# A change to a kernel

A Trainium2 kernel in Tile. Each change is traced through the code before it is run; then its result is given, and at the end why.

## The inputs

From the reference program:

~~~python
D_MODEL = 1024
BATCH = 1
SEQ = 1024
DEPTH = 1
D_MIX = D_MODEL
D_GM = D_MIX // 4
D_RG = D_MIX // 2
D_FT = D_MIX - D_GM - D_RG
GM_HEADS = 4
GM_HEAD_DIM = D_GM // GM_HEADS
GM_CHUNK = 128
RG_HEADS = 8
RG_HEAD_DIM = D_RG // RG_HEADS
RG_CONV = 4
RG_CONV_LEFT = 2
RG_C = 8.0
FT_GROUPS = 4
FT_GROUP_DIM = D_FT // FT_GROUPS
D_FF = 4 * D_MODEL
D_IN = 2 * D_GM + 2 * D_RG + D_FT
SPLITS = (D_GM, 2 * D_GM, 2 * D_GM + D_RG, 2 * D_GM + 2 * D_RG)
EPS = 1e-6
kernel_name = "hybrid_gmlp_rglru_fnet_encoder"
_drawn_inputs = setup_inputs
def setup_inputs(seed: int = 0) -> dict:
    key = jax.random.key(seed)
    ks = jax.random.split(key, 26)
    f32 = jnp.float32
    def nrm(k, shape, scale):
        return jax.random.normal(k, shape, f32) * scale
    def gain(k, shape):
        return 1.0 + 0.05 * jax.random.normal(k, shape, f32)
    u = jax.random.uniform(ks[17], (DEPTH, 2, RG_HEADS, RG_HEAD_DIM), f32, minval=0.9, maxval=0.999)
    a_base = u ** (1.0 / RG_C)
    rg_lam = jnp.log(a_base) - jnp.log1p(-a_base)
    return {
        "x": nrm(ks[0], (BATCH, SEQ, D_MODEL), 1.0),
        "c": nrm(ks[1], (BATCH, D_MODEL), 1.0),
        "w_ada": nrm(ks[2], (DEPTH, D_MODEL, 6 * D_MODEL), 0.5 * D_MODEL ** -0.5),
        "b_ada": nrm(ks[3], (DEPTH, 6 * D_MODEL), 0.01),
        "g_pre_mix": gain(ks[4], (DEPTH, D_MODEL)),
        "g_post_mix": gain(ks[5], (DEPTH, D_MODEL)),
        "w_in": nrm(ks[6], (DEPTH, D_MODEL, D_IN), D_MODEL ** -0.5),
        "gm_ln_g": gain(ks[7], (DEPTH, D_GM)),
        "gm_ln_b": nrm(ks[8], (DEPTH, D_GM), 0.01),
        "gm_w_s": nrm(ks[9], (DEPTH, GM_HEADS, GM_CHUNK, GM_CHUNK), GM_CHUNK ** -0.5),
        "gm_b_s": gain(ks[10], (DEPTH, GM_HEADS, GM_CHUNK)),
        "rg_conv_w": nrm(ks[11], (DEPTH, RG_CONV, D_RG), RG_CONV ** -0.5),
        "rg_conv_b": nrm(ks[12], (DEPTH, D_RG), 0.01),
        "rg_w_a": nrm(ks[13], (DEPTH, 2, RG_HEADS, RG_HEAD_DIM, RG_HEAD_DIM), RG_HEAD_DIM ** -0.5),
        "rg_b_a": nrm(ks[14], (DEPTH, 2, RG_HEADS, RG_HEAD_DIM), 0.01),
        "rg_w_x": nrm(ks[15], (DEPTH, 2, RG_HEADS, RG_HEAD_DIM, RG_HEAD_DIM), RG_HEAD_DIM ** -0.5),
        "rg_b_x": nrm(ks[16], (DEPTH, 2, RG_HEADS, RG_HEAD_DIM), 0.01),
        "rg_lam": rg_lam,
        "ft_w": nrm(ks[18], (DEPTH, FT_GROUPS, FT_GROUP_DIM, FT_GROUP_DIM), FT_GROUP_DIM ** -0.5),
        "ft_b": nrm(ks[19], (DEPTH, FT_GROUPS, FT_GROUP_DIM), 0.01),
        "g_mix_out": gain(ks[20], (DEPTH, D_MIX)),
        "w_out": nrm(ks[21], (DEPTH, D_MIX, D_MODEL), D_MIX ** -0.5),
        "g_pre_ff": gain(ks[22], (DEPTH, D_MODEL)),
        "g_post_ff": gain(ks[23], (DEPTH, D_MODEL)),
        "w_ff1": nrm(ks[24], (DEPTH, D_MODEL, D_FF), D_MODEL ** -0.5),
        "w_ff2": nrm(ks[25], (DEPTH, D_FF, D_MODEL), D_FF ** -0.5),
    }
def setup_inputs(seed=0):
    import zlib
    import numpy as np
    out = dict(_drawn_inputs(seed))
    spreads = {}
    factors = {'b_ada': 3.545,
     'g_pre_mix': 3.517,
     'g_post_mix': 3.531,
     'gm_ln_g': 33.548,
     'gm_ln_b': 64.0,
     'gm_b_s': 33.654,
     'rg_conv_b': 8.0,
     'rg_b_a': 64.0,
     'rg_b_x': 63.607,
     'ft_b': 39.466,
     'g_mix_out': 3.935,
     'g_pre_ff': 3.621,
     'g_post_ff': 3.984}
    for name, (base, spread) in spreads.items():
        noise = np.random.default_rng([zlib.crc32(name.encode()), seed]).standard_normal(out[name].shape)
        drawn = base * np.exp(spread * noise) if base else spread * noise
        out[name] = __import__('jax').numpy.asarray(drawn.astype(out[name].dtype))
    for name, factor in factors.items():
        out[name] = (out[name] * factor).astype(out[name].dtype)
    return out
~~~

## The kernel

This version passes the check below. Parts that the changes do not touch are left out, as marked.

~~~python
from contextlib import nullcontext
import concourse.bass as bass
import concourse.tile as tile
from concourse import mybir
from concourse._compat import with_exitstack
F32 = mybir.dt.float32
F32R = mybir.dt.float32r
AF = mybir.ActivationFunctionType
ALU = mybir.AluOpType
PSUM = bass.MemoryType.PSUM
MUL, ADD, SUB = ALU.mult, ALU.add, ALU.subtract
D = 1024
S = 1024
DFF = 4096
NK = 8
EPS = 1e-6
HALF = ((0, 512), (512, 1024))
PV = {}
_n = 0
for _name, _w in (("b_ada", 48), ("g_pre_mix", 8), ("g_post_mix", 8), ("g_pre_ff", 8), ("g_post_ff", 8),
                  ("g_mix_out", 8), ("conv_w", 16), ("conv_b", 4), ("b_a", 8), ("b_x", 8), ("lam", 8),
                  ("ft_b", 2), ("ln_g", 2), ("ln_b", 2)):
    PV[_name] = (_n, _w)
    _n += _w
NPV = _n
@with_exitstack
def trunk(ctx, tc, xT, c, pv, ident, w_ada, w_k, w_in, w_v, gates, k1, k2, k3, gmft, w_out, w_ff1, w_ff2, out):
    nc = tc.nc
    const = ctx.enter_context(tc.tile_pool(name="const", bufs=1))
    pool = ctx.enter_context(tc.tile_pool(name="pool", bufs=20))
    psum = ctx.enter_context(tc.tile_pool(name="psum", bufs=8, space=PSUM))
    dram = ctx.enter_context(tc.tile_pool(name="dram", bufs=1, space=bass.MemoryType.DRAM))
    V, A, G, T = nc.vector, nc.scalar, nc.gpsimd, nc.tensor
    def tt(name, dt=F32, n=1024):
        return pool.tile([128, n], dt, tag="t", name=name)
    def th(name, dt=F32, n=512):
        return pool.tile([128, n], dt, tag="h", name=name, bufs=7)
    def pb(name="pb"):
        return psum.tile([128, 512], F32, tag="b", name=name)
    def pa(name="pa"):
        return [pb(name), pb(name)]
    def act2(out, ps, func, **kw):
        for h, (a, b) in enumerate(HALF):
            A.activation(out=out[:, a:b], in_=ps[h], func=func, **kw)
    def ctile(name, n, dt=F32, bufs=1):
        return const.tile([128, n], dt, name=name, tag=name, bufs=bufs)
    pvt = ctile("pvt", NPV)
    idt = ctile("idt", 128)
    ones = ctile("ones", 128)
    eps = ctile("eps", 1)
    mod = ctile("mod", 48)
    ab = ctile("ab", 56)
    sp = ctile("sp", 64)
    HL = const.tile([128, 8, 2, 1024], F32R, name="HL", tag="HL")
    big = const.tile([128, 8, 1024], F32, name="big", tag="big")
    x1d = dram.tile([8, 128, 1024], F32, name="x1d", tag="x1d")
    a1, b1, a2, b2, g1, g2, bp1 = (ab[:, i * 8:i * 8 + 8] for i in range(7))
    def col(name, i, n=1):
        a = PV[name][0] + i
        return pvt[:, a:a + n]
    clock = [0.0]
    tasks = []
    busy = [False]
    class Task:
        def __init__(self, gen, delay):
            self.gen, self.at, self.done = gen, clock[0] + delay, False
            tasks.append(self)
        def step(self):
            busy[0] = True
            try:
                self.at = clock[0] + (next(self.gen) or 0.0)
            except StopIteration:
                self.done = True
                tasks.remove(self)
            busy[0] = False
    def spawn(gen, delay=0.0):
        return Task(gen, delay)
    def pump():
        if busy[0]:
            return
        n = 0
        while n < 64:
            due = [t for t in tasks if t.at <= clock[0]]
            if not due:
                return
            min(due, key=lambda t: t.at).step()
            n += 1
    def join(*ts):
        for t in ts:
            while not t.done:
                t.step()
    pe = [None]
    def behind():
        return tc.issue_after(pe[0]) if pe[0] is not None else nullcontext()
    def mm(o, w, x, start, stop, more=False):
        pe[0] = T.matmul(o, w, x, start=start, stop=stop, skip_group_check=more).ins
        n = 1
        for d in o.shape[1:]:
            n *= d
        clock[0] += n / 2400.0 * (4 if w.dtype == F32 else 1)
    def mm3(outs, wh, wl, xs, start, stop, more=False):
        n = len(outs)
        for i in range(n):
            mm(outs[i], wh, xs[i][0], start, False, more)
        for i in range(n):
            mm(outs[i], wh, xs[i][1], False, False, more)
        for i in range(n):
            mm(outs[i], wl, xs[i][0], False, stop, more)
        pump()
    def load(src, n=1024, name="raw", tag="r"):
        r = pool.tile([128, n], F32, tag=tag, name=name, bufs={"r": 4}.get(tag))
        nc.sync.dma_start(out=r, in_=src)
        return r
    def split(src, n=1024, hi=None, lo=None, eng=None):
        hi = tt("hi", F32R, n) if hi is None else hi
        lo = tt("lo", F32R, n) if lo is None else lo
        A.copy(hi, src)
        (eng or V).tensor_tensor(out=lo, in0=src, in1=hi, op=SUB)
        return hi, lo
    wlist = []
    for m in (0, 1, 4, 5):
        wlist.append((("in", m), w_in[m], G))
    for i in range(2):
        wlist.append((("v", i), w_v[i], G))
    for m in (6, 7):
        wlist.append((("in", m), w_in[m], G))
    KO = (6, 7, 0, 1, 2, 3, 4, 5)
    for k in KO:
        wlist.append((("out", k), w_out[k], G))
    for f in range(4):
        wlist.append((("1", f), w_ff1[f], V))
    for b in (0, 1):
        for f in (2 * b, 2 * b + 1):
            wlist.append((("2", f), w_ff2[f], V))
    for f in (30, 31):
        wlist.append((("2", f), w_ff2[f], V))
    windex = {key: i for i, (key, _, _) in enumerate(wlist)}
    wtile, wpos = {}, [0]
    def prep_to(i):
        while wpos[0] <= min(i, len(wlist) - 1):
            key, src, eng = wlist[wpos[0]]
            wtile[key] = split(load(src, tag="r"), eng=eng)
            wpos[0] += 1
    def want(key, ahead=2):
        prep_to(windex[key] + ahead)
        return wtile[key]
    def hx(k, a, b):
        return HL[:, k, 0, a:b], HL[:, k, 1, a:b]
    def rstd(ss, n, dst, w=512):
        c = w // 128
        with behind():
            for i in range(c):
                mm(dst[:, i:i + 1], ss[:, i * 128:(i + 1) * 128], ones[:, 0:1], True, True)
        sd = ctile("sd", 8, bufs=4)
        dg = ctile("dg", 512)
        A.activation(out=sd[:, 0:c], in_=dst[:, 0:c], func=AF.Sqrt, scale=1.0 / n, bias=eps)
        V.reciprocal(sd[:, 4:4 + c], sd[:, 0:c])
        V.tensor_tensor(out=dg[:, 0:w].rearrange("p (i j) -> p i j", i=c),
                        in0=idt.unsqueeze(1).to_broadcast([128, c, 128]),
                        in1=sd[:, 4:4 + c].unsqueeze(2).to_broadcast([128, c, 128]), op=MUL)
        yield 2.6
        with behind():
            mm(dst[:, 0:w], ones, dg[:, 0:w], True, True)
    def run(gen):
        for _ in gen:
            pass
    nc.sync.dma_start(out=pvt, in_=pv)
    cond = tt("cond")
    nc.sync.dma_start(out=cond, in_=c)
    G.memset(ones, 1.0)
    G.memset(eps, EPS)
    def load_x(hh, m):
        a, b = HALF[hh]
        nc.sync.dma_start(out=big[:, m:m + 2, a:b], in_=xT[m:m + 2, :, a:b].rearrange("m p s -> p m s"))
    for m in range(0, 8, 2):
        load_x(0, m)
        if m == 0:
            nc.sync.dma_start(out=idt, in_=ident)
    sg = tt("sg")
    A.activation(out=sg, in_=cond, func=AF.Tanh, scale=0.5)
    V.tensor_scalar(out=sg, in0=sg, scalar1=1.0, scalar2=0.5, op0=ADD, op1=MUL)
    V.tensor_tensor(out=cond, in0=cond, in1=sg, op=MUL)
    def xsum(hh, m, ss, eng):
        a, b = HALF[hh]
        for k in (m, m + 1):
            if k == 0:
                A.activation(out=ss, in_=big[:, k, a:b], func=AF.Square)
                continue
            sq = th("sq")
            A.activation(out=sq, in_=big[:, k, a:b], func=AF.Square)
            eng.tensor_tensor(out=ss, in0=ss, in1=sq, op=ADD)
    wr, ar, wka, wkb = {}, {}, {}, {}
    def stage_load(k):
        wr[k] = load(w_k[k], 768, "wkr", "r")
        ar[k] = (load(w_ada[8 + k], tag="t"), load(w_ada[k], tag="t"))
    def stage_mod(k):
        r1, r0 = ar.pop(k)
        G.tensor_tensor(out=r0, in0=r0, in1=cond, op=MUL)
        V.scalar_tensor_tensor(out=r1, in0=r1, scalar=1.0, in1=cond, op0=MUL, op1=MUL,
                               accum_out=mod[:, 8 + k:9 + k])
        V.scalar_tensor_tensor(out=a1[:, k:k + 1], in0=mod[:, 8 + k:9 + k], scalar=bp1[:, k:k + 1],
                               in1=col("g_pre_mix", k), op0=ADD, op1=MUL)
        raw = wr.pop(k)
        if k % 2 == 0:
            wka[k // 2] = tt("wka", F32R)
        wa, wb = wka[k // 2], tt("wkb", F32R)
        o = (k % 2) * 512
        split(raw[:, 0:256], 256, wa[:, o:o + 256], wa[:, o + 256:o + 512])
        split(raw[:, 256:768], 512, wb[:, 0:512], wb[:, 512:1024])
        wkb[k] = wb
        A.activation(out=r0, in_=r0, func=AF.Copy, accum_out=mod[:, k:k + 1])
        V.tensor_scalar(out=b1[:, k:k + 1], in0=mod[:, k:k + 1], scalar1=col("b_ada", k), scalar2=None, op0=ADD)
    def stage_h(k, hh, rx):
        a, b = HALF[hh]
        xk = big[:, k, a:b]
        V.scalar_tensor_tensor(out=xk, in0=xk, scalar=a1[:, k:k + 1], in1=rx[hh], op0=MUL, op1=MUL)
        A.activation(out=HL[:, k, 0, a:b], in_=xk, func=AF.Identity, bias=b1[:, k:k + 1])
        V.scalar_tensor_tensor(out=HL[:, k, 1, a:b], in0=xk, scalar=b1[:, k:k + 1], in1=HL[:, k, 0, a:b],
                               op0=ADD, op1=SUB)
    def kw(k, m):
        if m < 2:
            o = (k % 2) * 512 + m * 128
            return wka[k // 2][:, o:o + 128], wka[k // 2][:, o + 256:o + 384]
        o = (m - 2) * 128
        return wkb[k][:, o:o + 128], wkb[k][:, o + 512:o + 640]
    def stage_mm(k, hh, ps, ms):
        for m in ms:
            mm3([ps[m]], *kw(k, m), [hx(k, *HALF[hh])], k == 0, k == 7)
    rx = pa("rx")
    ss0 = th("ss")
    for m in range(0, 8, 2):
        xsum(0, m, ss0, V)
    stage_load(0)
    stage_load(1)
    V.tensor_scalar(out=bp1, in0=col("b_ada", 8, 8), scalar1=1.0, scalar2=None, op0=ADD)
    run(rstd(ss0, D, rx[0]))
    stage_mod(0)
    stage_h(0, 0, rx)
    stage_load(2)
    stage_mod(1)
    ss1 = th("ss")
    ps = [pb("zk%d" % i) for i in range(6)]
    def evac_z(m, ps, hh, eng):
        a, b = HALF[hh]
        src = ps[m]
        if eng is A:
            A.copy(big[:, 2 + m, a:b], src)
        else:
            V.tensor_copy(big[:, 2 + m, a:b], src)
    for k in range(8):
        stage_mm(k, 0, ps, range(6))
# ... lines 252 to 261 left out
        if k == 6:
            run(rstd(ss1, D, rx[1]))
    def consts():
        lam = col("lam", 0, 8)
        V.tensor_scalar(out=s0, in0=lam, scalar1=-1.0, scalar2=None, op0=MUL)
        V.tensor_tensor(out=s1, in0=lam, in1=s0, op=ALU.max)
        A.activation(out=s2, in_=s1, func=AF.Exp, scale=-1.0)
        V.tensor_scalar(out=s1, in0=s2, scalar1=2.0, scalar2=None, op0=ADD)
        V.reciprocal(s1, s1)
        V.tensor_tensor(out=s1, in0=s1, in1=s2, op=MUL)
        V.tensor_tensor(out=s2, in0=s1, in1=s1, op=MUL)
        V.tensor_scalar(out=s3, in0=s2, scalar1=2.0 / 19, scalar2=2.0 / 17, op0=MUL, op1=ADD)
        for q in (15, 13, 11, 9, 7, 5, 3, 1):
            V.tensor_tensor(out=s3, in0=s3, in1=s2, op=MUL)
            V.tensor_scalar(out=s3, in0=s3, scalar1=2.0 / q, scalar2=None, op0=ADD)
        V.tensor_tensor(out=s3, in0=s3, in1=s1, op=MUL)
        V.tensor_scalar(out=s0, in0=s0, scalar1=0.0, scalar2=None, op0=ALU.max)
        V.tensor_tensor(out=s3, in0=s3, in1=s0, op=ADD)
        V.tensor_scalar(out=m4, in0=s3, scalar1=-4.0, scalar2=None, op0=MUL)
        V.tensor_scalar(out=p2, in0=s3, scalar1=2.0, scalar2=None, op0=MUL)
        V.tensor_scalar(out=bah, in0=col("b_a", 0, 8), scalar1=0.5, scalar2=None, op0=MUL)
        V.tensor_scalar(out=bxh, in0=col("b_x", 0, 8), scalar1=0.5, scalar2=None, op0=MUL)
# ... lines 284 to 301 left out
    def ada(blk):
        r = load(w_ada[blk], tag="r")
        V.scalar_tensor_tensor(out=r, in0=r, scalar=1.0, in1=cond, op0=MUL, op1=MUL,
                               accum_out=mod[:, blk:blk + 1])
    def vec(dst, blk, gname, one):
        V.tensor_tensor(out=dst, in0=mod[:, blk:blk + 8], in1=col("b_ada", blk, 8), op=ADD)
        if one:
            V.tensor_scalar(out=dst, in0=dst, scalar1=1.0, scalar2=None, op0=ADD)
        if gname:
            V.tensor_tensor(out=dst, in0=dst, in1=col(gname, 0, 8), op=MUL)
    def ada_all():
        for blk in range(16, 48):
            ada(blk)
            yield 2.6
        vec(g1, 16, "g_post_mix", False)
        vec(b2, 24, None, False)
        vec(a2, 32, "g_pre_ff", True)
        vec(g2, 40, "g_post_ff", False)
    def z_mm(m, halves=(0, 1), p=None, ahead=2):
        wh, wl = want(("in", m), ahead)
        p = pa("z") if p is None else p
        for k in range(8):
            cs = slice(k * 128, k * 128 + 128)
            mm3([p[h] for h in halves], wh[:, cs], wl[:, cs],
                [hx(k, *HALF[h]) for h in halves], k == 0, k == 7)
        return p
    xr_t, xs_t = {}, {}
    def conv(t):
        z = big[:, 2 + t, :]
        xr = tt("xr")
        V.tensor_scalar(out=xr, in0=z, scalar1=col("conv_w", 8 + t), scalar2=col("conv_b", t), op0=MUL, op1=ADD)
        for k, (o0, o1, i0, i1) in ((0, (2, 1024, 0, 1022)), (1, (1, 1024, 0, 1023)), (3, (0, 1023, 1, 1024))):
            V.scalar_tensor_tensor(out=xr[:, o0:o1], in0=z[:, i0:i1], scalar=col("conv_w", k * 4 + t),
                                   in1=xr[:, o0:o1], op0=MUL, op1=ADD)
            yield 0.9
        xr_t[t] = xr
        xs_t[t] = split(xr)
    gs_t = {}
    def gate_w(t):
        gr = load(gates[t], 512, "graw")
        gs = tt("gs", F32R)
        split(gr, 512, gs[:, 0:512], gs[:, 512:1024])
        gs_t[t] = gs
    def rg(t):
        gs = gs_t.pop(t)
        xh, xl = xs_t.pop(t)
# ... lines 348 to 387 left out
        G.tensor_tensor(out=st[0][1], in0=st[0][1], in1=st[1][1], op=ADD)
# ... lines 389 to 405 left out
    def ysplit(k, hh):
        a, b = HALF[hh]
        split(big[:, k, a:b], 512, HL[:, k, 0, a:b], HL[:, k, 1, a:b])
# ... lines 409 to 425 left out
    def ft_fold(t):
        z = big[:, 6 + t, :]
        P = tt("pq")
        G.tensor_copy(P[:, 0:513:512], z[:, 0:513:512])
        G.tensor_tensor(out=P[:, 1:512], in0=z[:, 1:512], in1=z[:, 1023:512:-1], op=ADD)
        G.tensor_tensor(out=P[:, 513:1024], in0=z[:, 1:512], in1=z[:, 1023:512:-1], op=SUB)
        q = P[:, 512:1024]
        F = tt("fo")
        G.tensor_tensor(out=F[:, 0:256], in0=P[:, 0:256], in1=P[:, 512:256:-1], op=ADD)
        G.tensor_tensor(out=F[:, 256:512], in0=P[:, 0:256], in1=P[:, 512:256:-1], op=SUB)
        G.memset(F[:, 512:513], 0.0)
        G.tensor_tensor(out=F[:, 513:768], in0=q[:, 1:256], in1=q[:, 511:256:-1], op=SUB)
        G.tensor_tensor(out=F[:, 768:1023], in0=q[:, 1:256], in1=q[:, 511:256:-1], op=ADD)
# ... lines 439 to 443 left out
    def ft_g():
        gt = th("ftg")
        p = pb("gp")
        for t in range(2):
            for i in range(2):
                o = (t * 2 + i) * 128
                mm(p[:, o:o + 128], kt[2][:, 514 + i * 128:642 + i * 128], gm[:, 768 + t * 128:896 + t * 128],
                   True, True)
        A.copy(gt, p)
        return gt
    def ft_a(t, F, ex, gt):
        p = pa("fa")
        for j in range(8):
            o = (t * 2 + j // 4) * 128
            mm(p[j // 4][:, (j % 4) * 128:(j % 4) * 128 + 128], F[:, j * 128:j * 128 + 128], gt[:, o:o + 128], True, True)
            pump()
        q = pb("fx")
        mm(q[:, 0:128], ex, gt[:, t * 256:t * 256 + 128], True, True)
        at, ax = tt("at"), th("ax", F32, 128)
        act2(at, p, AF.Copy)
        A.copy(ax, q[:, 0:128])
        return at, ax
# ... lines 466 to 473 left out
        for dst, pairs in ((Es, ((ba[4], sinE[0]), (ba[5], sinE[1]))),
                           (Ec, ((ba[0], cosE[0]), (ba[1], cosE[1]), (ax, cosE[2]))),
                           (Os, ((ba[6], sinO[0]), (ba[7], sinO[1]))),
                           (Oc, ((ba[2], cosO[0]), (ba[3], cosO[1])))):
# ... lines 478 to 486 left out
        V.scalar_tensor_tensor(out=y[:, 0:513:2], in0=Ec, scalar=b, in1=Es, op0=ADD, op1=SUB)
        V.scalar_tensor_tensor(out=y[:, 514:1024:2], in0=Ec[:, 255:0:-1], scalar=b, in1=Es[:, 255:0:-1], op0=ADD, op1=ADD)
        V.scalar_tensor_tensor(out=y[:, 1:512:2], in0=Oc, scalar=b, in1=Os, op0=ADD, op1=SUB)
        V.scalar_tensor_tensor(out=y[:, 513:1024:2], in0=Oc[:, ::-1], scalar=b, in1=Os[:, ::-1], op0=ADD, op1=ADD)
    def rg_all():
        for t in range(4):
            if t + 1 < 4:
                gate_w(t + 1)
                nxt = conv(t + 1)
            else:
                nxt = iter(())
            for w in rg(t):
                yield w
                next(nxt, None)
            for w in nxt:
                yield w
# ... lines 503 to 519 left out
    F = [ft_fold(t) for t in range(2)]
    for t in range(1):
        act2(big[:, t, :], z_mm(t, ahead=1), AF.Copy)
    FA = [ft_a(t, *F[t], gt) for t in range(2)]
# ... lines 524 to 535 left out
        A.activation(out=big[:, t, :], in_=big[:, t, :], func=AF.Gelu_apprx_tanh)
    for t in range(2):
        A.activation(out=graw[t], in_=graw[t], func=AF.Gelu_apprx_tanh)
        V.tensor_tensor(out=big[:, 2 + t, :], in0=big[:, 2 + t, :], in1=graw[t], op=MUL)
# ... lines 540 to 546 left out
    def vchunk(n):
        return vs[n // 4][:, (n % 4) * 256:(n % 4) * 256 + 256]
    def lnorm():
        for n in range(8):
            V.bn_stats(out=st6[:, n * 6:n * 6 + 6], in_=vchunk(n))
            V.bn_aggr(out=mv[:, n * 2:n * 2 + 2], in_=st6[:, n * 6:n * 6 + 6])
        mv3 = mv.rearrange("p (n k) -> p n k", k=2)
        A.activation(out=rsv[:, 0:8], in_=mv3[:, :, 1], func=AF.Sqrt, bias=eps)
        yield 0.1
        V.reciprocal(rsv[:, 0:8], rsv[:, 0:8])
        V.scalar_tensor_tensor(out=rsv[:, 8:16], in0=mv3[:, :, 0], scalar=-1.0, in1=rsv[:, 0:8], op0=MUL, op1=MUL)
        for n in range(8):
            V.tensor_scalar(out=vchunk(n), in0=vchunk(n), scalar1=rsv[:, n:n + 1], scalar2=rsv[:, 8 + n:9 + n],
                            op0=MUL, op1=ADD)
            yield 0.4
    tln = spawn(lnorm(), 0.0)
    pump()
    tgf = [spawn(norm_group((6, 7), 256), 1.0)]
    def smix():
        tg = th("tg", F32, 256)
        p = pb("rw")
        for h in range(4):
            q = (h % 2) * 64
            mm(p[q:q + 64, (h // 2) * 128:(h // 2) * 128 + 128], ones[:, 0:64], wsT[:, h * 128:h * 128 + 128],
               True, True)
        for t in range(2):
            cs = slice(t * 128, t * 128 + 128)
            V.scalar_tensor_tensor(out=tg[:, cs], in0=p[:, cs], scalar=col("ln_b", t), in1=bsb[:, cs],
                                   op0=MUL, op1=ADD)
        out = []
        for t in range(2):
            p = pa("sp")
            for n in range(8):
                for h in (2 * t, 2 * t + 1):
                    q = (h % 2) * 64
                    mm(p[n // 4][q:q + 64, (n % 4) * 128:(n % 4) * 128 + 128], vchunk(n)[:, h * 64:h * 64 + 64],
                       wsT[:, h * 128:h * 128 + 128], True, True)
                pump()
            s = tt("sg")
            for h, (a, b) in enumerate(HALF):
                V.scalar_tensor_tensor(out=s[:, a:b].rearrange("p (n q) -> p n q", n=4),
                                       in0=p[h].rearrange("p (n q) -> p n q", n=4), scalar=col("ln_g", t),
                                       in1=tg[:, t * 128:t * 128 + 128].unsqueeze(1).to_broadcast([128, 4, 128]),
                                       op0=MUL, op1=ADD)
            out.append(s)
        return out
    def gate(t, p, halves):
        a, b = HALF[halves[0]][0], HALF[halves[-1]][1]
        g = th("gg", F32, b - a)
        for h in halves:
            A.activation(out=g[:, HALF[h][0] - a:HALF[h][1] - a], in_=p[h], func=AF.Gelu_apprx_tanh)
        y = big[:, 2 + t, a:b]
        V.tensor_tensor(out=y, in0=y, in1=g, op=MUL)
    pz = [pa("z"), pa("z")]
    for t in range(2):
        z_mm(6 + t, (0,), pz[t])
        gate(2 + t, pz[t], (0,))
    join(tln)
    sgt = smix()
    for t in range(2):
        V.tensor_tensor(out=big[:, t, :], in0=big[:, t, :], in1=sgt[t], op=MUL)
    tgf.append(spawn(norm_group((0, 1), 256), 2.0))
    def norm_rg(hh):
        a, b = HALF[hh]
        s = th("gss")
        for j, k in enumerate((2, 3, 4, 5)):
            if j == 0:
                A.activation(out=s, in_=big[:, k, a:b], func=AF.Square)
            else:
                q = th("gsq")
                A.activation(out=q, in_=big[:, k, a:b], func=AF.Square)
                V.tensor_tensor(out=s, in0=s, in1=q, op=ADD)
        yield 2.6
        rp = pb("grs")
        yield from rstd(s, 512, rp)
        for k in (2, 3, 4, 5):
            yk = big[:, k, a:b]
            V.scalar_tensor_tensor(out=yk, in0=yk, scalar=col("g_mix_out", k), in1=rp, op0=MUL, op1=MUL)
            ysplit(k, hh)
    tn0 = spawn(norm_rg(0), 0.6)
    for t in range(2):
        z_mm(6 + t, (1,), pz[t])
        gate(2 + t, pz[t], (1,))
    join(*tgf)
    for k in KO[0:4]:
        ysplit(k, 0)
    for k in KO[0:4]:
        ysplit(k, 1)
    tn1 = spawn(norm_rg(1), 0.6)
    osum = {}
    def o_evac(m, hh, p):
        a, b = HALF[hh]
        A.copy(big[:, m, a:b], p)
        if m == 0:
            osum[hh] = th("os")
            A.activation(out=osum[hh], in_=p, func=AF.Square)
        else:
            q = th("oq")
            A.activation(out=q, in_=p, func=AF.Square)
            V.tensor_tensor(out=osum[hh], in0=osum[hh], in1=q, op=ADD)
    def proj(hh, outer, late):
        a, b = HALF[hh]
        n = 4 if outer else 0
        ps = [pb("op%d" % i) for i in range(n)]
        for j, k in enumerate(KO if outer else ()):
            if j == 4:
                join(*late)
            wh, wl = want(("out", k))
            for m in range(n):
                cs = slice(m * 128, m * 128 + 128)
                mm3([ps[m]], wh[:, cs], wl[:, cs], [hx(k, a, b)], j == 0, j == 7)
        for m in range(n):
            o_evac(m, hh, ps[m])
        for m in range(n, 8):
            q = pb("op")
            cs = slice(m * 128, m * 128 + 128)
            for j, k in enumerate(KO):
                wh, wl = wtile["out", k]
                mm3([q], wh[:, cs], wl[:, cs], [hx(k, a, b)], j == 0, j == 7)
            o_evac(m, hh, q)
    def load_half(src, m, hh):
        a, b = HALF[hh]
        xh = pool.tile([128, 512], F32, tag="y", name="xh", bufs=6)
        nc.sync.dma_start(out=xh, in_=src[m][:, a:b])
        return xh
    def resid(hh):
        a, b = HALF[hh]
        r1 = pb("r1")
        yield from rstd(osum[hh], D, r1)
        s = th("xs")
        for m in range(8):
            o = big[:, m, a:b]
            V.scalar_tensor_tensor(out=o, in0=o, scalar=g1[:, m:m + 1], in1=r1, op0=MUL, op1=MUL)
            V.tensor_tensor(out=o, in0=o, in1=load_half(xT, m, hh), op=ADD)
            nc.scalar.dma_start(out=x1d[m][:, a:b], in_=o)
            if m == 0:
                A.activation(out=s, in_=o, func=AF.Square)
            else:
                q = th("xq")
                A.activation(out=q, in_=o, func=AF.Square)
                V.tensor_tensor(out=s, in0=s, in1=q, op=ADD)
            yield 2.1
        yield 2.0
        r2 = pb("r2")
        yield from rstd(s, D, r2)
        for m in range(8):
            o = big[:, m, a:b]
            u = th("u2")
            V.scalar_tensor_tensor(out=u, in0=o, scalar=a2[:, m:m + 1], in1=r2, op0=MUL, op1=MUL)
            A.activation(out=HL[:, m, 0, a:b], in_=u, func=AF.Identity, bias=b2[:, m:m + 1])
            V.scalar_tensor_tensor(out=HL[:, m, 1, a:b], in0=u, scalar=b2[:, m:m + 1], in1=HL[:, m, 0, a:b],
                                   op0=ADD, op1=SUB)
            yield 1.2
    proj(0, True, (tn0,))
    join(tn1, tad)
    tr0 = spawn(resid(0), 0.5)
    proj(1, False, ())
    join(tr0)
    ft = {}
    def ff1(f, halves, ahead=2):
        wh, wl = want(("1", f), ahead)
        p = {h: pb("f1") for h in halves}
        a, b = HALF[halves[0]][0], HALF[halves[-1]][1]
        if len(halves) == 2:
            hi, lo = tt("fh", F32R), tt("fl", F32R)
            for h in halves:
                ft[f, h] = (hi[:, HALF[h][0]:HALF[h][1]], lo[:, HALF[h][0]:HALF[h][1]])
            ft[f] = (hi, lo)
        else:
            hl = tt("fhl", F32R)
            hi, lo = ft[f, halves[0]] = hl[:, 0:512], hl[:, 512:1024]
        for k in range(8):
            cs = slice(k * 128, k * 128 + 128)
            mm3([p[h] for h in halves], wh[:, cs], wl[:, cs],
                [hx(k, *HALF[h]) for h in halves], k == 0, k == 7)
        r = tt("fr", F32, b - a)
        for h in halves:
            A.activation(out=r[:, HALF[h][0] - a:HALF[h][1] - a], in_=p[h], func=AF.Relu)
        A.activation(out=hi, in_=r, func=AF.Square)
        V.tensor_tensor(out=r, in0=r, in1=r, op=MUL)
        V.tensor_tensor(out=lo, in0=r, in1=hi, op=SUB)
    def ff2(b, halves, first, ahead=2):
        fs = (2 * b, 2 * b + 1)
        ws = [want(("2", f), ahead) for f in fs]
        for m in range(8):
            p = {h: pb("f2") for h in halves}
            cs = slice(m * 128, m * 128 + 128)
            for j, f in enumerate(fs):
                mm3([p[h] for h in halves], ws[j][0][:, cs], ws[j][1][:, cs],
                    [ft[f, h] for h in halves], j == 0, j == 1)
            for h in halves:
                acc = big[:, m, HALF[h][0]:HALF[h][1]]
                if first:
                    V.tensor_copy(acc, p[h])
                else:
                    V.tensor_tensor(out=acc, in0=acc, in1=p[h], op=ADD)
    order = [None]
    def hlsplit(raw, eng, name):
        t = tt(name, F32R)
        with tc.issue_after(order[0]) if order[0] is not None else nullcontext():
            order[0] = A.copy(t[:, 0:512], raw).ins
        eng.tensor_tensor(out=t[:, 512:1024], in0=raw, in1=t[:, 0:512], op=SUB)
        return t[:, 0:512], t[:, 512:1024]
    def comb(x, y, op, eng, name):
        t = th(name)
        eng.tensor_tensor(out=t, in0=x, in1=y, op=op)
        return t
    hT = {}
    def h_comb(p):
        def raw(k, h):
            t = th("hr")
            a, b = HALF[h]
            G.tensor_tensor(out=t, in0=HL[:, k, 0, a:b], in1=HL[:, k, 1, a:b], op=ADD)
            return t
        b11, b12 = raw(p, 0), raw(p, 1)
        T1 = comb(b12, b11, SUB, V, "hT")
# ... lines 763 to 769 left out
        hT["M6", p] = hlsplit(T2, V, "hc")
        dst = HL[:, p, 0, 512:1024], HL[:, p, 1, 512:1024]
        A.copy(dst[0], T4)
        V.tensor_tensor(out=dst[1], in0=T4, in1=dst[0], op=SUB)
        hT["M4", p] = dst
        hT["M1", p] = hx(p, 0, 512)
        hT["M2", p] = hx(4 + p, 0, 512)
        hT["M3", p] = hx(4 + p, 512, 1024)
    O1 = ("M1", "M2", "M6", "M5", "M7", "M4", "M3")
    O2 = ("M2", "M1", "M4", "M5", "M7", "M3", "M6")
    class FF1:
        def __init__(self, b):
            self.b, self.S, self.W = b, {}, {}
        def load(self):
            b = self.b
            wa, wb = (load(w_ff1[f]) for f in (2 * b, 2 * b + 1))
            self.a = wa[:, 0:512], wa[:, 512:1024], wb[:, 0:512], wb[:, 512:1024]
        def prep(self, i):
            a11, a12, a21, a22 = self.a
            S, q = self.S, O1[i]
            if q == "M6":
                S[1] = comb(a21, a22, ADD, G, "S1")
                S[2] = comb(S[1], a11, SUB, G, "S2")
            raw = {"M1": lambda: a11, "M2": lambda: a12, "M4": lambda: a22, "M5": lambda: S[1],
                   "M6": lambda: S[2], "M7": lambda: comb(a11, a21, SUB, G, "S3"),
                   "M3": lambda: comb(a12, S[2], SUB, V, "S4")}[q]()
            self.W[q] = hlsplit(raw, G, "wc")
        def step(self, i):
            q = O1[i]
            if i == 0:
                self.y = [pool.tile([128, 512], F32, tag="y", name="y", bufs=6) for _ in range(4)]
            c11, c12, c21, c22 = self.y
            first = q != "M2"
            if first:
                self.p = pb("f1")
                if q == "M5":
                    self.p5 = self.p
            p = self.p
            wh, wl = self.W.pop(q)
            for k in range(4):
                cs = slice(k * 128, k * 128 + 128)
                mm3([p], wh[:, cs], wl[:, cs], [hT[q, k]], first and k == 0, k == 3, not first)
            if q == "M1":
                A.copy(c21, p)
            elif q == "M2":
                A.activation(out=c11, in_=p, func=AF.Relu)
                A.activation(out=c11, in_=c11, func=AF.Square)
            elif q == "M6":
                V.tensor_tensor(out=c21, in0=c21, in1=p, op=ADD)
            elif q == "M5":
                V.tensor_tensor(out=c12, in0=c21, in1=p, op=ADD)
            elif q == "M7":
                V.tensor_tensor(out=c21, in0=c21, in1=p, op=ADD)
                V.tensor_tensor(out=c22, in0=c21, in1=self.p5, op=ADD)
            elif q == "M4":
                V.tensor_tensor(out=c21, in0=c21, in1=p, op=SUB)
                self.act(c21)
            else:
                V.tensor_tensor(out=c12, in0=c12, in1=p, op=ADD)
                self.act(c12)
                self.act(c22)
                ya_t[self.b] = self.y
        def act(self, c):
            A.activation(out=c, in_=c, func=AF.Relu)
            A.activation(out=c, in_=c, func=AF.Square)
    class FF2:
        def __init__(self, b):
            self.b, self.S, self.W, self.X = b, {}, {}, {}
        def load(self):
            b = self.b
            ra, rb = (load(w_ff2[f]) for f in (2 * b, 2 * b + 1))
            self.a = ra[:, 0:512], rb[:, 0:512], ra[:, 512:1024], rb[:, 512:1024]
        def prep(self, i):
            a11, a12, a21, a22 = self.a
            S, q = self.S, O2[i]
            if q == "M5":
                S[1] = comb(a21, a22, ADD, G, "S1")
            if q == "M3":
                S[2] = comb(S[1], a11, SUB, G, "S2")
            raw = {"M1": lambda: a11, "M2": lambda: a12, "M4": lambda: a22, "M5": lambda: S[1],
                   "M6": lambda: S[2], "M7": lambda: comb(a11, a21, SUB, G, "S3"),
                   "M3": lambda: comb(S[2], a12, SUB, V, "S4")}[q]()
            self.W[q] = hlsplit(raw, G, "wc")
        def xprep(self, i):
            b11, b12, b21, b22 = ya_t[self.b]
            S, q = self.S, O2[i]
            if q == "M4":
                S["T1"] = comb(b12, b11, SUB, V, "T1")
                S["T2"] = comb(b22, S["T1"], SUB, V, "T2")
            raw = {"M1": lambda: b11, "M2": lambda: b21, "M3": lambda: b22, "M5": lambda: S["T1"],
                   "M6": lambda: S["T2"], "M4": lambda: comb(S["T2"], b21, SUB, V, "T4"),
                   "M7": lambda: comb(b22, b12, SUB, V, "T3")}[q]()
            self.X[q] = hlsplit(raw, V, "xc")
        def step(self, i):
            q = O2[i]
            first = q not in ("M1", "M5", "M3")
            if first:
                self.p = [pb("f2") for _ in range(4)]
            ps = self.p
            wh, wl = self.W.pop(q)
            x = self.X.pop(q)
            for m in range(4):
                cs = slice(m * 128, m * 128 + 128)
                mm3([ps[m]], wh[:, cs], wl[:, cs], [x], first, True, not first)
            for m in range(4):
                acc, op = {"M2": (big[:, 4 + m, 0:512], SUB), "M1": (big[:, m, 0:512], ADD),
                           "M4": (big[:, 4 + m, 0:512], SUB), "M5": (big[:, 4 + m, 512:1024], ADD),
                           "M7": (big[:, 4 + m, 0:512], ADD), "M3": (big[:, m, 512:1024], ADD),
                           "M6": (big[:, 4 + m, 0:512], ADD)}[q]
                V.tensor_tensor(out=acc, in0=acc, in1=ps[m], op=op)
    ya_t = {}
    def last(b, lo, hi):
        fs = (2 * b, 2 * b + 1)
        ws = [want(("2", f)) for f in fs]
        n = hi - lo
        sm = th("fs", F32, n)
        for m in range(8):
            p = pb("f3")[:, 0:n]
            cs = slice(m * 128, m * 128 + 128)
            for j, f in enumerate(fs):
                mm3([p], ws[j][0][:, cs], ws[j][1][:, cs], [(ft[f][0][:, lo:hi], ft[f][1][:, lo:hi])], j == 0, j == 1)
            acc = big[:, m, lo:hi]
            V.tensor_tensor(out=acc, in0=acc, in1=p, op=ADD)
            if m == 0:
                A.activation(out=sm, in_=acc, func=AF.Square)
            else:
                q = th("fq", F32, n)
                A.activation(out=q, in_=acc, func=AF.Square)
                V.tensor_tensor(out=sm, in0=sm, in1=q, op=ADD)
        return sm
    def finish(sm, lo, hi):
        n = hi - lo
        xin = []
        for m in range(0, 8, 2):
            xh = tt("xh", F32, 2 * n).rearrange("p (m s) -> p m s", m=2)
            nc.sync.dma_start(out=xh, in_=x1d[m:m + 2, :, lo:hi].rearrange("m p s -> p m s"))
            xin.append(xh)
        r = pb("r3")
        yield from rstd(sm, D, r, n)
        for m in range(8):
            o = big[:, m, lo:hi]
            V.scalar_tensor_tensor(out=o, in0=o, scalar=g2[:, m:m + 1], in1=r[:, 0:n], op0=MUL, op1=MUL)
            (G if m % 3 == 1 else V).tensor_tensor(out=o, in0=o, in1=xin[m // 2][:, m % 2, :], op=ADD)
            if m % 2 == 1:
                nc.sync.dma_start(out=out[m - 1:m + 1, :, lo:hi].rearrange("m p s -> p m s"),
                                  in_=big[:, m - 1:m + 1, lo:hi])
            yield 0.9
    tr1 = spawn(resid(1), 0.5)
    for f in range(4):
        ff1(f, (0,), min(2, 3 - f))
    ff2(0, (0,), True, 1)
    ff2(1, (0,), False, 0)
    join(tr1)
    def h_all():
        for p in range(4):
            h_comb(p)
            yield 4.0
    B0 = 2
    b1s = {b: FF1(b) for b in range(B0, 16)}
    b2s = {b: FF2(b) for b in range(B0, 15)}
    b1s[B0].load()
    for f in range(4):
        ff1(f, (1,))
    th_ = spawn(h_all(), 0.0)
    ff2(0, (1,), True)
    ff2(1, (1,), False)
    join(th_)
    for m in range(4):
        V.tensor_tensor(out=big[:, m, 512:1024], in0=big[:, 4 + m, 512:1024], in1=big[:, m, 512:1024], op=SUB)
        V.tensor_tensor(out=big[:, 4 + m, 512:1024], in0=big[:, 4 + m, 512:1024], in1=big[:, 4 + m, 0:512], op=SUB)
        V.tensor_tensor(out=big[:, 4 + m, 0:512], in0=big[:, 4 + m, 0:512], in1=big[:, m, 0:512], op=SUB)
    OFF, LEAD, XLEAD, LOAD = 3.0, 4.0, 3.0, 8.0
    ev = []
    for b in range(B0, 16):
        t0 = 14.0 * (b - B0)
        if b > B0:
            ev.append((t0 - LOAD, b1s[b].load, ()))
        for i in range(7):
            ev.append((t0 + 2 * i - LEAD, b1s[b].prep, (i,)))
            ev.append((t0 + 2 * i, b1s[b].step, (i,)))
        if b < 15:
            t0 += 14.0 + OFF
            ev.append((t0 - LOAD, b2s[b].load, ()))
            for i in range(7):
                ev.append((t0 + 2 * i - LEAD, b2s[b].prep, (i,)))
                ev.append((t0 + 2 * i - XLEAD, b2s[b].xprep, (i,)))
                ev.append((t0 + 2 * i, b2s[b].step, (i,)))
    for _, fn, args in sorted(ev, key=lambda e: e[0]):
        fn(*args)
    for j, f in enumerate((30, 31)):
        hi, lo = tt("fh", F32R), tt("fl", F32R)
        for h, (a, b) in enumerate(HALF):
            split(ya_t[15][2 * j + h], 512, hi[:, a:b], lo[:, a:b])
        ft[f] = (hi, lo)
    for m in range(4):
        V.tensor_tensor(out=big[:, 4 + m, 0:512], in0=big[:, 4 + m, 0:512], in1=big[:, m, 0:512], op=ADD)
    for m in range(4):
        G.tensor_tensor(out=big[:, 4 + m, 512:1024], in0=big[:, 4 + m, 512:1024], in1=big[:, 4 + m, 0:512], op=ADD)
        G.tensor_tensor(out=big[:, m, 512:1024], in0=big[:, 4 + m, 512:1024], in1=big[:, m, 512:1024], op=SUB)
    tf = None
    for lo, hi in ((0, 512), (512, 768), (768, 1024)):
        sm = last(15, lo, hi)
        if tf is not None:
            join(tf)
        tf = spawn(finish(sm, lo, hi), 0.6)
    join(tf)
def _layout(inp):
    import numpy as np
    f = lambda n: np.asarray(inp[n])
    cols = lambda v: v.reshape(-1, 128).T
    dt = f("x").dtype
    pv = np.concatenate([
        cols(f("b_ada")[0]), cols(f("g_pre_mix")[0]), cols(f("g_post_mix")[0]), cols(f("g_pre_ff")[0]),
        cols(f("g_post_ff")[0]), cols(f("g_mix_out")[0]), cols(f("rg_conv_w")[0].reshape(-1)),
        cols(f("rg_conv_b")[0]), cols(f("rg_b_a")[0].reshape(-1)), cols(f("rg_b_x")[0].reshape(-1)),
        cols(f("rg_lam")[0].reshape(-1)), cols(f("ft_b")[0].reshape(-1)), cols(f("gm_ln_g")[0]),
        cols(f("gm_ln_b")[0])], axis=1)
    w_in = f("w_in")[0]
    wi = w_in.reshape(8, 128, 14, 128).transpose(2, 1, 0, 3).reshape(14, 128, 1024)[:8]
    wv = w_in[:, 256:512].reshape(2, 4, 128, 256).transpose(0, 2, 1, 3).reshape(2, 128, 1024)
    gates = np.zeros((4, 128, 2, 2, 128), dt)
    for j, n in enumerate(("rg_w_a", "rg_w_x")):
        w = f(n)[0].reshape(2, 4, 2, 64, 64)
        for e in range(2):
            gates[:, e * 64:e * 64 + 64, :, j, e * 64:e * 64 + 64] = w[:, :, e].transpose(1, 2, 0, 3)
    gates = gates.reshape(4, 128, 512)
    ftw = np.zeros((128, 2, 128), dt)
    w = f("ft_w")[0].reshape(2, 2, 64, 64)
    for e in range(2):
        ftw[e * 64:e * 64 + 64, :, e * 64:e * 64 + 64] = w[:, e].transpose(1, 0, 2)
    bs = np.repeat(f("gm_b_s")[0].reshape(2, 2, 1, 128), 64, axis=2).reshape(2, 128, 128).transpose(1, 0, 2)
    gmft = np.concatenate([f("gm_w_s")[0].transpose(2, 0, 1).reshape(128, 512), bs.reshape(128, 256),
                           ftw.reshape(128, 256)], axis=1)
    tw = 2 * np.pi / S
    t = np.arange(128)[:, None]
    p = np.arange(257)[None, :]
    o = 2 * np.arange(256)[None, :] + 1
    c2 = np.zeros((128, 257))
    c2[0] = 1.0 - 2.0 * (np.arange(257) % 2)
    k1 = np.concatenate([np.cos(tw * (2 * p * t % S)), np.cos(tw * (2 * p * (t + 128) % S)), c2], axis=1)
    u = np.arange(64)
    ang = 2 * np.pi * (u[:, None] * u[None, :] % 64) / 64
    ch = np.zeros((128, 2, 128))
    for e in range(2):
        ch[e * 64:e * 64 + 64, 0, e * 64:e * 64 + 64] = np.cos(ang) / 256
        ch[e * 64:e * 64 + 64, 1, e * 64:e * 64 + 64] = np.sin(ang) / 256
    k2 = np.concatenate([np.sin(tw * (2 * p * t % S)), np.sin(tw * (2 * p * (t + 128) % S)), ch.reshape(128, 256)], axis=1)
    k3 = np.concatenate([np.cos(tw * (o * t % S)), np.cos(tw * (o * (t + 128) % S)),
                         np.sin(tw * (o * (t + 1) % S)), np.sin(tw * (o * (t + 129) % S))], axis=1)
    f32 = np.float32
    return {
        "xT": f("x")[0].T.reshape(8, 128, 1024),
        "c": np.broadcast_to(f("c")[0], (128, 1024)),
        "pv": pv,
        "ident": np.eye(128, dtype=f32),
        "w_ada": f("w_ada")[0].T.reshape(48, 128, 1024),
        "w_k": w_in[:, 1024:].reshape(8, 128, 768),
        "w_in": wi,
        "w_v": wv,
        "gates": gates,
        "k1": k1.astype(f32), "k2": k2.astype(f32), "k3": k3.astype(f32),
        "gmft": gmft,
        "w_out": f("w_out")[0].reshape(8, 128, 1024),
        "w_ff1": f("w_ff1")[0].reshape(8, 128, 32, 128).transpose(2, 1, 0, 3).reshape(32, 128, 1024),
        "w_ff2": f("w_ff2")[0].reshape(32, 128, 1024),
    }
def kernel(**inputs):
# ... lines 1037 to 1041 left out
    for name, a in _layout(inputs).items():
        a = np.ascontiguousarray(a)
        arrays[f"in_{name}_dram"] = a
        args.append(nc.dram_tensor(f"in_{name}_dram", a.shape, mybir.dt.from_np(a.dtype), kind="ExternalInput").ap())
    args.append(nc.dram_tensor("out_0_dram", (8, 128, 1024), F32, kind="ExternalOutput").ap())
    with tile.TileContext(nc) as tc:
        trunk(tc, *args)
    r = run_bass_kernel_spmd(nc, [arrays], core_ids=[0])
    o = r.results[0]["out_0_dram"].reshape(1024, 1024)
    return np.ascontiguousarray(o.T)[None]
~~~

## The check

Each version is built for the chip and then run in the instruction-level simulator with its race detector on. The run must end, and the outputs must be finite and agree with the reference within bounds. A version can fail by a data race, a semaphore race, a deadlock, NaN or inf, wrong values, a read of memory that it has not written, or a refusal by the build. The simulator fills memory that was never written with NaN and refuses most reads of bytes that still belong to an earlier tile. Tile gives a tile its slot at its first write; tiles of one tag take their slots in the order in which the code first writes them, while other ready work may be reordered; a deadlock over slots is found when the kernel is built. The race detector takes semaphore waits and drains, with what follows from them, as order. Queue order serves between TensorE's matmuls and transposes, except in the row-tile case below; on another engine it does not order a compute instruction's write after an earlier compute instruction's read, whatever the distance. It also counts as data races, when nothing orders them, two engines on one PSUM bank and 32-partition quadrant, reads included; two matmuls from different row tiles of one tiling mode into one bank and quadrant; and two Pool instructions in which different Q7 cores both read or both write the same 16 partitions, the cores being counted from each operand's start partition. A wait on an engine's compute instruction covers its earlier compute instructions. Most reads of SBUF or PSUM bytes last written under another tensor's name are refused, padding included.

## Change 1, to the kernel above

~~~diff
--- before.py
+++ after.py
@@ -34,7 +34,7 @@
     def tt(name, dt=F32, n=1024):
         return pool.tile([128, n], dt, tag="t", name=name)
     def th(name, dt=F32, n=512):
-        return pool.tile([128, n], dt, tag="h", name=name, bufs=7)
+        return pool.tile([128, n], dt, tag="h", name=name, bufs=8)
     def pb(name="pb"):
         return psum.tile([128, 512], F32, tag="b", name=name)
     def pa(name="pa"):
@@ -107,9 +107,10 @@
         for i in range(n):
             mm(outs[i], wl, xs[i][0], False, stop, more)
         pump()
+    ld = [None]
     def load(src, n=1024, name="raw", tag="r"):
         r = pool.tile([128, n], F32, tag=tag, name=name, bufs={"r": 4}.get(tag))
-        nc.sync.dma_start(out=r, in_=src)
+        ld[0] = nc.sync.dma_start(out=r, in_=src).ins
         return r
     def split(src, n=1024, hi=None, lo=None, eng=None):
         hi = tt("hi", F32R, n) if hi is None else hi
@@ -148,9 +149,11 @@
         return HL[:, k, 0, a:b], HL[:, k, 1, a:b]
     def rstd(ss, n, dst, w=512):
         c = w // 128
+        ss = ss if isinstance(ss, list) else [ss]
         with behind():
             for i in range(c):
-                mm(dst[:, i:i + 1], ss[:, i * 128:(i + 1) * 128], ones[:, 0:1], True, True)
+                for j, t in enumerate(ss):
+                    mm(dst[:, i:i + 1], t[:, i * 128:(i + 1) * 128], ones[:, 0:1], j == 0, j == len(ss) - 1)
         sd = ctile("sd", 8, bufs=4)
         dg = ctile("dg", 512)
         A.activation(out=sd[:, 0:c], in_=dst[:, 0:c], func=AF.Sqrt, scale=1.0 / n, bias=eps)
@@ -666,7 +669,7 @@
             o_evac(m, hh, q)
     def load_half(src, m, hh):
         a, b = HALF[hh]
-        xh = pool.tile([128, 512], F32, tag="y", name="xh", bufs=6)
+        xh = pool.tile([128, 512], F32, tag="y", name="xh", bufs=5)
         nc.sync.dma_start(out=xh, in_=src[m][:, a:b])
         return xh
     def resid(hh):
@@ -797,7 +800,7 @@
         def step(self, i):
             q = O1[i]
             if i == 0:
-                self.y = [pool.tile([128, 512], F32, tag="y", name="y", bufs=6) for _ in range(4)]
+                self.y = [pool.tile([128, 512], F32, tag="y", name="y", bufs=5) for _ in range(4)]
             c11, c12, c21, c22 = self.y
             first = q != "M2"
             if first:
@@ -882,7 +885,7 @@
         fs = (2 * b, 2 * b + 1)
         ws = [want(("2", f)) for f in fs]
         n = hi - lo
-        sm = th("fs", F32, n)
+        sm = [th("fs", F32, n) for _ in range(2)]
         for m in range(8):
             p = pb("f3")[:, 0:n]
             cs = slice(m * 128, m * 128 + 128)
@@ -890,30 +893,74 @@
                 mm3([p], ws[j][0][:, cs], ws[j][1][:, cs], [(ft[f][0][:, lo:hi], ft[f][1][:, lo:hi])], j == 0, j == 1)
             acc = big[:, m, lo:hi]
             V.tensor_tensor(out=acc, in0=acc, in1=p, op=ADD)
-            if m == 0:
-                A.activation(out=sm, in_=acc, func=AF.Square)
+            if m < 2:
+                A.activation(out=sm[m], in_=acc, func=AF.Square)
             else:
                 q = th("fq", F32, n)
                 A.activation(out=q, in_=acc, func=AF.Square)
-                V.tensor_tensor(out=sm, in0=sm, in1=q, op=ADD)
+                (G if m % 2 else V).tensor_tensor(out=sm[m % 2], in0=sm[m % 2], in1=q, op=ADD)
         return sm
+    def load_x1(lo, hi):
+        n = hi - lo
+        g = 1024 // n
+        xin = []
+        for m in range(0, 8, g):
+            xh = tt("xh", F32, g * n).rearrange("p (m s) -> p m s", m=g)
+            with tc.issue_after(ld[0]):
+                nc.sync.dma_start(out=xh, in_=x1d[m:m + g, :, lo:hi].rearrange("m p s -> p m s"))
+            xin += [xh[:, i, :] for i in range(g)]
+        return xin
     def finish(sm, lo, hi):
         n = hi - lo
-        xin = []
-        for m in range(0, 8, 2):
-            xh = tt("xh", F32, 2 * n).rearrange("p (m s) -> p m s", m=2)
-            nc.sync.dma_start(out=xh, in_=x1d[m:m + 2, :, lo:hi].rearrange("m p s -> p m s"))
-            xin.append(xh)
+        xin = load_x1(lo, hi)
         r = pb("r3")
         yield from rstd(sm, D, r, n)
         for m in range(8):
             o = big[:, m, lo:hi]
             V.scalar_tensor_tensor(out=o, in0=o, scalar=g2[:, m:m + 1], in1=r[:, 0:n], op0=MUL, op1=MUL)
-            (G if m % 3 == 1 else V).tensor_tensor(out=o, in0=o, in1=xin[m // 2][:, m % 2, :], op=ADD)
+            G.tensor_tensor(out=o, in0=o, in1=xin[m], op=ADD)
             if m % 2 == 1:
                 nc.sync.dma_start(out=out[m - 1:m + 1, :, lo:hi].rearrange("m p s -> p m s"),
                                   in_=big[:, m - 1:m + 1, lo:hi])
             yield 0.9
+    def last128(b, lo, hi):
+        fs = (2 * b, 2 * b + 1)
+        ws = [want(("2", f)) for f in fs]
+        xh = tt("xh").rearrange("p (m s) -> p m s", m=8)
+        with tc.issue_after(ld[0]):
+            nc.sync.dma_start(out=xh, in_=x1d[:, :, lo:hi].rearrange("m p s -> p m s"))
+        r = pb("r4")
+        sq, og = [], []
+        for g in range(2):
+            p = pb("f4")
+            for i in range(4):
+                cs = slice((g * 4 + i) * 128, (g * 4 + i) * 128 + 128)
+                for j, f in enumerate(fs):
+                    mm3([p[:, i * 128:i * 128 + 128]], ws[j][0][:, cs], ws[j][1][:, cs],
+                        [(ft[f][0][:, lo:hi], ft[f][1][:, lo:hi])], j == 0, j == 1)
+            acc = big[:, 4 * g:4 * g + 4, lo:hi]
+            V.tensor_tensor(out=acc, in0=acc, in1=p.rearrange("p (m s) -> p m s", m=4), op=ADD)
+            q = th("fq")
+            A.activation(out=q.rearrange("p (m s) -> p m s", m=4), in_=acc, func=AF.Square)
+            sq += [q[:, i * 128:i * 128 + 128] for i in range(4)]
+        for m in range(8):
+            A.activation(out=big[:, m, lo:hi], in_=big[:, m, lo:hi], func=AF.Copy, scale=g2[:, m:m + 1])
+        with behind():
+            for i, q in enumerate(sq):
+                mm(r[:, 0:1], q, ones[:, 0:1], i == 0, i == 7)
+        sd = ctile("sd", 8, bufs=4)
+        dg = th("dgl", F32, 128)
+        A.activation(out=sd[:, 0:1], in_=r[:, 0:1], func=AF.Sqrt, scale=1.0 / D, bias=eps)
+        V.reciprocal(sd[:, 4:5], sd[:, 0:1])
+        V.tensor_scalar(out=dg[:, 0:128], in0=idt, scalar1=sd[:, 4:5], scalar2=None, op0=MUL)
+        yield 0.5
+        with behind():
+            mm(r[:, 0:128], ones, dg[:, 0:128], True, True)
+        for g in range(2):
+            acc = big[:, 4 * g:4 * g + 4, lo:hi]
+            V.tensor_tensor(out=acc, in0=acc, in1=r[:, 0:128].unsqueeze(1).to_broadcast([128, 4, 128]), op=MUL)
+            V.tensor_tensor(out=acc, in0=acc, in1=xh[:, 4 * g:4 * g + 4, :], op=ADD)
+            nc.sync.dma_start(out=out[4 * g:4 * g + 4, :, lo:hi].rearrange("m p s -> p m s"), in_=acc)
     tr1 = spawn(resid(1), 0.5)
     for f in range(4):
         ff1(f, (0,), min(2, 3 - f))
@@ -966,13 +1013,12 @@
     for m in range(4):
         G.tensor_tensor(out=big[:, 4 + m, 512:1024], in0=big[:, 4 + m, 512:1024], in1=big[:, 4 + m, 0:512], op=ADD)
         G.tensor_tensor(out=big[:, m, 512:1024], in0=big[:, 4 + m, 512:1024], in1=big[:, m, 512:1024], op=SUB)
-    tf = None
-    for lo, hi in ((0, 512), (512, 768), (768, 1024)):
-        sm = last(15, lo, hi)
-        if tf is not None:
-            join(tf)
-        tf = spawn(finish(sm, lo, hi), 0.6)
-    join(tf)
+    sm = last(15, 0, 512)
+    tf = spawn(finish(sm, 0, 512), 3.0)
+    sm = last(15, 512, 896)
+    tg = spawn(finish(sm, 512, 896), 2.4)
+    run(last128(15, 896, 1024))
+    join(tf, tg)
 def _layout(inp):
     import numpy as np
     f = lambda n: np.asarray(inp[n])
~~~

### Trace

1. Hunks in order.
- `th`: tag h goes from 7 to 8 slots of 2 KiB.
- `load`: records the last load DMA in `ld[0]`.
- `rstd`: accepts a list and accumulates it into one PSUM column.
- `load_half` and `FF1.step`: tag y goes from 6 to 5 slots.
- `last`: two sums `sm[0..1]`, odd m added on G.
- `load_x1` (new), `finish`: g = 1024 // n blocks per DMA; all residual adds on G.
- `last128` (new): banks r4 and f4, tiles xh, fq, dgl, sd.
- Tail: ranges 0:512, 512:896, 896:1024, with two `finish` tasks alive.

2. SBUF: h gains 2048 bytes per partition and y loses 2048. The total is unchanged, and `dgl` fits an h slot.

3. Does tag y survive with 5 slots? Let FF1(b) start at t0 and FF2(b) at t0+17. FF2(b).xprep(i) runs at t0+14+2i and reads y(b) = b11, b12, b21, b22 = c11, c12, c21, c22. In O2 order:
- i=0, M2, t0+14: reads b21.
- i=1, M1, t0+16: reads b11.
- i=2, M4, t0+18: T1 reads b12 and b11, T2 reads b22, T4 reads b21. This is the last read of b11 and b21.
- i=4, M7, t0+22: `comb(b22, b12, ...)`, the last read of both.
- i=6, M3, t0+26: the table gives `"M3": lambda: b22`, and O2 index 5 is M3, so the time is t0+24, not t0+26. b22 is last read at t0+24, b12 at t0+22.

4. FF1(b+1) starts at t0+14. Its first writes are c21 (M1, `A.copy(c21, p)`) at t0+14, c11 (M2) at t0+16, c12 (M5, i=3) at t0+20 and c22 (M7, i=4) at t0+22. Live count in code order:
- t0+14: 4 old + c21' = 5.
- t0+16: c11' makes 6; no old tile is free before t0+18.
- t0+18: two freed, 4.
- t0+20: 5.
- t0+22: FF1's step(4) against FF2(b).xprep(4). The sort is stable and FF2(b)'s events were appended before FF1(b+1)'s, so xprep comes first, frees b12, and the count stays 5.

The peak of 6 equals the old constant `bufs=6`. With 5, the write of c11' must wait for a reader that stands later in the code.

5. Can that wait be met by reordering? c11' is `A.activation(out=c11, in_=p, func=AF.Relu)`. It needs b11 or b21 released, so T1 (frees b11) or T4 (frees b21) of xprep(2) must run. These are V instructions writing th tiles. Tiles of one tag are first written in code order, so T1 needs every earlier h tile to have been written. The h tiles before t0+18 are the `comb` results of the preps:
- FF1(b+1).prep(i) at t0+10+2i: S1 and S2 at i=2 (t0+14), S3 at i=4 (t0+18, appended later than xprep(2)).
- FF2(b).prep(i) at t0+13+2i: M2, M1 and M4 at t0+13, 15, 17 make no comb.
- FF2(b−1).prep and xprep end by t0+12.

Those h tiles depend on weights and on older work only, not on c11'. With 8 slots, the holders at t0+18 are S1 and S2 of FF1(b+1) and at most remnants of FF2(b−1), which are released by earlier splits. T1 finds a slot.

6. What releases b11? Its readers are xprep(1) at t0+16, `hlsplit(raw=b11)`, and T1. By the stable sort xprep(1) stands before step(1) of FF1(b+1) at t0+16. Its `A.copy` is chained by `order[0]` only to earlier hlsplit copies, and its tt tile precedes c11' in code. T1 reads b12 and b11, both finished at t0+12. So T1 can be hoisted, b11 is freed, and c11' gets that slot. Nothing in T1's inputs depends on c11'. On TensorE, later work that needs c11's bank likely waits only briefly, since psum has 8 slots. The cycle does not close; the cost is a stall.

7. The rest of the cycle with 5 slots. After the hoist, the live tiles are b12, b21, b22, c21', c11' = 5. T2 and T4 need only h slots, and T4's read plus xprep(0) frees b21, giving 4. c12' gives 5, and c22' follows b12's release at t0+22. The last trip, b=15: y(15) is read by the final `split`, and no further y tile follows. In `resid`, each xh is consumed by the add in the same trip.

8. `rstd` with a list: for column i, j=0 has start and j=1 accumulates, then column i+1 starts. The Trainium skill, PSUM — Partial Sum Buffer, states that a starting matmul clears the bank's bits and not the data. Each column's group is complete before the next begins, so the values stay. For n=384, c=3: `sd[:, 0:3]`, `sd[:, 4:7]` and `dg[:, 0:384]` are in range, and `r[:, 0:384]` is wholly written by the ones matmul.

9. `load_x1`: n=512 gives g=2, 1024 columns. n=384 gives g=2, 768 columns, 4 tiles, and `xin` has 8 entries. `issue_after(ld[0])` points backward to the load of w_ff2[31] or similar on the same queue, and that load waits for nothing that comes behind the `xh` DMAs, so it adds no cycle. x1d was written in `resid` through a Tile DRAM tile.

10. G operands: `sm[1]`, `q`, `o` and `xin[m]` are all SBUF, fp32, starting at partition 0, so each core keeps its own 16 partitions. `sm[0]` and `sm[1]` are first written at m=0 and m=1, before the adds at m≥2.

11. `last128`: four groups share bank p at columns i*128. Each runs its six matmuls (start on the first of j=0, stop on the last of j=1) before the next starts, and V reads all 512 columns afterwards. The Copy with `scale=g2[:, m:m+1]` follows the Square in code, and both touch `big`, so the sum is of unscaled values. The output is acc·g2·rstd + x1, as in `finish`. The sum `r[:, 0:1]` is [128 tokens, 1] over 8 blocks. dg = idt × rstd per partition, and ones.T @ dg puts the rstd of token j in column j. A pointer scale on Copy is a new form; the ScalarE page lists per-partition scale for ACTIVATE, and the kernel's Copy calls so far carry none.

12. Tail slots. Tag h: sm(2) + sm(2) + rotating fq + 2 fq + dgl stays within 8, and the first pair is freed by tf's rstd. Tag t: ws 4, ft 4, xin 4 + 4 + 1 = 17 of 20. PSUM: r3, r3, r4 and rotating f3/f4, under 8. The shared `dg` is written by tf, then read after `yield 2.6`. tg spawns only after `last(15, 512, 896)`, whose 48 matmuls of 384/2400 add 7.7 to the clock. tf starts at 3.0, adds little, and resumes near 5.7, so its read of `dg` is traced before tg overwrites it. `last128` uses its own `dgl`. tf and tg write disjoint columns of `big`.

13. h_comb's h tiles are partly left out and gain a slot; they are not traced further.

14. No certain fault was found. The riskiest item is tag y at 5 slots against a code-order peak of 6. It is closed by `S["T1"] = comb(b12, b11, SUB, V, "T1")` being free to run ahead and release b11. A build deadlock remains possible, and a refusal of the scaled Copy less so. The forecast is a pass.

Verdict before the run: it passes the check (chance of passing: 60 in 100).

### Result

The version passed the check.

## Why change 1 passed

A near version deadlocked:

~~~text
DeadlockException: Deadlock detected!
Tile dg_8258 (needed by I-8261, InstTensorScalarPtr from kernel.py::952) is waiting for a slot of tag 'dg' (without tag= or offset=, a tile's tag is its name) of pool 'const' (bufs=1); all of that tag's slots are held by dg_8234.
If the tiles on a line above must be live at the same time, raise bufs= for their tag or give some of them another tag.
  line 1090, in kernel: with tile.TileContext(nc) as tc:
~~~

From that version to this one:

~~~diff
--- before.py
+++ after.py
@@ -108,7 +108,8 @@
             mm(outs[i], wl, xs[i][0], False, stop, more)
         pump()
+    ld = [None]
     def load(src, n=1024, name="raw", tag="r"):
         r = pool.tile([128, n], F32, tag=tag, name=name, bufs={"r": 4}.get(tag))
-        nc.sync.dma_start(out=r, in_=src)
+        ld[0] = nc.sync.dma_start(out=r, in_=src).ins
         return r
     def split(src, n=1024, hi=None, lo=None, eng=None):
@@ -906,5 +907,6 @@
         for m in range(0, 8, g):
             xh = tt("xh", F32, g * n).rearrange("p (m s) -> p m s", m=g)
-            nc.sync.dma_start(out=xh, in_=x1d[m:m + g, :, lo:hi].rearrange("m p s -> p m s"))
+            with tc.issue_after(ld[0]):
+                nc.sync.dma_start(out=xh, in_=x1d[m:m + g, :, lo:hi].rearrange("m p s -> p m s"))
             xin += [xh[:, i, :] for i in range(g)]
         return xin
@@ -926,5 +928,6 @@
         ws = [want(("2", f)) for f in fs]
         xh = tt("xh").rearrange("p (m s) -> p m s", m=8)
-        nc.sync.dma_start(out=xh, in_=x1d[:, :, lo:hi].rearrange("m p s -> p m s"))
+        with tc.issue_after(ld[0]):
+            nc.sync.dma_start(out=xh, in_=x1d[:, :, lo:hi].rearrange("m p s -> p m s"))
         r = pb("r4")
         sq, og = [], []
@@ -947,5 +950,5 @@
                 mm(r[:, 0:1], q, ones[:, 0:1], i == 0, i == 7)
         sd = ctile("sd", 8, bufs=4)
-        dg = ctile("dg", 512)
+        dg = th("dgl", F32, 128)
         A.activation(out=sd[:, 0:1], in_=r[:, 0:1], func=AF.Sqrt, scale=1.0 / D, bias=eps)
         V.reciprocal(sd[:, 4:5], sd[:, 0:1])
~~~

The narrowest place is the single slot of tag `dg` in the tail. `tg = spawn(finish(sm, 512, 896), 2.4)` falls due inside `last128`, whose 48 matmuls of 128/2400 add 2.56 to the clock. The 15th or 16th `pump()` starts tg: its `rstd` writes `dg` and stops at `yield 2.6`. No later pump finds it due, so its reader `mm(dst[:, 0:w], ones, dg[:, 0:w], True, True)` is traced only in `join(tf, tg)`. There `with behind()` queues it after `pe[0]`, the last matmul of `last128`.

In the near version `last128` took `dg = ctile("dg", 512)`. Its write, `V.tensor_scalar(out=dg[:, 0:128], ...)`, matches I-8261, an InstTensorScalarPtr. The message gives the rule: with bufs=1, dg_8258 waits for the slot held by dg_8234. Tiles of one tag are first written in code order, and tg's is the last `dg` written before this one, so the holder is tg's tile. From the code, that tile is released only by tg's matmul, which is queued behind the matmul that reads dg_8258. The cycle is found at build, so no program results.

`dg = th("dgl", F32, 128)` takes a slot of tag h instead and removes that wait. tf and tg share `dg` safely because tf's read is traced before tg is spawned. The pass is a simulator result; the chip was not run.

The trace in hindsight. Step 12 decided it with "`last128` uses its own `dgl`", but did not trace that tg holds `dg` until `join(tf, tg)`. Step 14 ranked tag y above this risk.

False details:
- Step 3, "i=6, M3, t0+26": i=5, t0+24, corrected there; so is "the last read of both" at i=4, which holds for b12 only.
- Step 6, "both finished at t0+12": b11 is final at t0+2.
- Step 12, "tf starts at 3.0 ... resumes near 5.7": pumps come every 0.48, so 3.36 and about 6.25, still before 7.68.

Step 9's "or similar" was a guess, and `w_ff2[31]` is wrong: `ff2(1, (1,), False)` with `ahead=2` loads it before the event loop, so the last `load` is that of `w_ff2[29]` in `b2s[14].load`. The edge still points backward. Step 13 rested on left-out lines. The result settles step 14's doubts for build and simulator: tag y schedules with 5 slots, and the scaled Copy is accepted.

To carry over. When a change leaves a spawned task paused at a `yield` while other code allocates from the same one-slot tag, find where the paused tile's last reader is traced and whether `issue_after` queues it behind an instruction that needs the new tile.
